# Causal pooling, layer norms and a top-4 mixture of 32 experts

A Trainium2 kernel in Tile, and a series of changes to it. Each change is traced through the code, then its result is given.

The prologue loads `x` transposed and pools it over four windows. It then normalises, routes each of 256 tokens to four of 32 experts with TensorE, VectorE and ScalarE, and records gates and slot places in SBUF. The main loop walks the experts in pairs: TensorE gathers up to 64 tokens per expert with a 0/1 matrix and multiplies by `w1`. `swiglu` runs on ScalarE and VectorE around TensorE transposes, and TensorE multiplies by `w2` and scatters the result back with gate weights. Sums collect in `acc` in SBUF; for the last pairs they collect in four PSUM banks `z`, which are normalised in `store`, and, if any expert has more than 64 tokens, a `tc.If` adds the tokens past the first 64 to `acc` and stores again. Weights stream through four `wpool` slots, PSUM tiles share eight one-bank slots by tag, and semaphores derived from tile accesses order the engines, with `issue_after` fixing issue order on one engine.

## The inputs

The reference program's inputs, by name, type and shape:

~~~text
x: float32 [1, 256, 1024]
meta_tokens: float32 [16, 1024]
pool_w: float32 [1, 4, 256, 256]
pool_scale: float32 [1, 1024]
attn_w_in: float32 [0, 1024, 3088]
attn_b_f: float32 [0, 16]
attn_w_out: float32 [0, 1024, 1024]
ln_g: float32 [1, 2, 1024]
ln_b: float32 [1, 2, 1024]
router_w: float32 [1, 1024, 32]
router_b: float32 [1, 32]
w1: float32 [1, 32, 1024, 2048]
b1: float32 [1, 32, 2048]
w2: float32 [1, 32, 1024, 1024]
b2: float32 [1, 32, 1024]
~~~

## The kernel

This version passes the check below.

~~~python
from contextlib import ExitStack
import concourse.bass as bass
import concourse.tile as tile
from concourse import mybir
from concourse.bass import ds
from concourse.masks import make_identity
from concourse._compat import with_exitstack
F32 = mybir.dt.float32
BF16 = mybir.dt.bfloat16
I32 = mybir.dt.int32
U32 = mybir.dt.uint32
AF = mybir.ActivationFunctionType
ALU = mybir.AluOpType
AX = mybir.AxisListType
P = 128
D = 1024
SEQ = 256
NT = SEQ // P
N_META = 16
WINDOWS = (2, 4, 8, 16)
G = len(WINDOWS)
GD = D // G
E = 32
K = 4
CAP = 64
KC = D // P
LIMIT = 7.0
SWIGLU_ALPHA = 1.702
DN_ALPHA = 2.0 ** 0.25
EPS = 1e-5
W_BUFS = 4
WARM = 4
REST = 8
LEN = N_META + SEQ
AUX = 5 * KC + E + KC * E
@with_exitstack
def moe_trunk(ctx: ExitStack, tc: tile.TileContext, x, pool_w, aux_in, b1_in, w1, w2, w2_last, b2, out):
    nc = tc.nc
    const = ctx.enter_context(tc.tile_pool(name="const", bufs=1))
    small = ctx.enter_context(tc.tile_pool(name="small", bufs=2))
    mid = ctx.enter_context(tc.tile_pool(name="mid", bufs=2))
    wpool = ctx.enter_context(tc.tile_pool(name="wpool", bufs=W_BUFS))
    psum = ctx.enter_context(tc.tile_pool(name="psum", bufs=1, space=bass.MemoryType.PSUM))
    def bank(tag, bufs):
        return psum.tile([P, 512], F32, tag=tag, name=f"ps_{tag}", bufs=bufs)
    def bank_h():
        return bank("h", 2)
    turns = [0, 0]
    def bank_t(i=None):
        if i is None:
            i = turns[0] = 1 - turns[0]
        return bank(f"t{i}", 1)
    def bank_y():
        return bank("y", 1)
    def bank_o(i=None):
        if i is None:
            i = turns[1] = (turns[1] + 1) % 3
        return bank(f"o{i}", 1)
    ident = const.tile([P, P], F32, name="ident")
    make_identity(nc, ident)
    slots = const.tile([P, CAP], F32, name="slots")
    eids = const.tile([P, E], F32, name="eids")
    ones_f = const.tile([P, P], F32, name="ones_f")
    nc.vector.memset(ones_f, 1.0)
    eps_in = const.tile([P, 1], F32, name="eps_in")
    nc.vector.memset(eps_in, EPS / DN_ALPHA ** 2)
    eps_out = const.tile([P, 1], F32, name="eps_out")
    nc.vector.memset(eps_out, EPS)
    root = const.tile([P, 1], F32, name="root")
    ones_b = const.tile([P, P], BF16, name="ones_b")
    nc.vector.memset(ones_b, 1.0)
    before = const.tile([P, P], BF16, name="before")
    h = const.tile([P, NT, D], F32, name="h")
    b2r = const.tile([E + 1, D], F32, name="b2r")
    aux = const.tile([P, AUX], F32, name="aux")
    b1 = const.tile([P, 2 * KC * E], F32, name="b1")
    psT, g0T, b0T, g1T, b1nT = (aux[:, i * KC:(i + 1) * KC] for i in range(5))
    rb = aux[:, 5 * KC:5 * KC + E]
    rw = aux[:, 5 * KC + E:].rearrange("p (k e) -> p k e", e=E)
    b1T = b1.rearrange("p (c e u) -> p c e u", c=KC, u=2)
    gates = const.tile([P, NT, E], F32, name="gates")
    place = const.tile([P, NT, E], F32, name="place")
    over = const.tile([1, 1], I32, name="over")
    def spread(row, i, p):
        for k in range(4):
            spread.last = nc.tensor.matmul(p[:, k * P:(k + 1) * P], rhs=ident, start=True, stop=True,
                                           lhsT=row[:, 4 * i + k:4 * i + k + 1].to_broadcast([P, P]))
        return p
    def columns():
        return [mid.tile([P, KC // 2, 2 * CAP], F32, tag=f"xg{i}", name=f"xg{i}") for i in range(2)]
    def stats(st, z, i):
        nc.vector.bn_stats(st[:, i, :], z[i])
    def moments(z, mv, st=None):
        if st is None:
            st = small.tile([P, 2, 6], F32, name="ln_st")
            for i in range(2):
                stats(st, z, i)
        nc.vector.bn_aggr(mv, st)
    def rstd(mv, eps):
        v = small.tile([P, NT], F32, name="ln_v")
        y = small.tile([P, NT], F32, name="ln_y")
        a = small.tile([P, NT], F32, name="ln_a")
        rstd.root = nc.scalar.activation(a, mv[:, :, 1], AF.Sqrt, bias=eps)
        nc.vector.tensor_scalar(v, mv[:, :, 1], eps, -0.5, op0=ALU.add, op1=ALU.mult)
        nc.vector.reciprocal(y, a)
        nc.vector.tensor_mul(a, y, y)
        nc.vector.tensor_mul(a, a, v)
        nc.vector.scalar_tensor_tensor(y, a, 1.5, y, op0=ALU.add, op1=ALU.mult)
        return y
    def halves(t):
        return [t[:, i:i + 512] for i in range(0, D, 512)]
    def dispatch(places, d):
        for t in range(NT):
            nc.vector.tensor_tensor(d[:, t], slots.unsqueeze(1).to_broadcast([P, 2, CAP]),
                                    places[:, t].unsqueeze(2).to_broadcast([P, 2, CAP]), op=ALU.is_equal)
    def gather(d, xg, banks):
        n = KC // len(banks)
        for b, bank_b in enumerate(banks):
            p = bank_b()
            for k in range(b * n, (b + 1) * n):
                for t in range(NT):
                    nc.tensor.matmul(p[:, (k % n) * P:(k % n + 1) * P], lhsT=h[:, t, k * P:(k + 1) * P],
                                     rhs=d[:, t].rearrange("p i s -> p (i s)"), start=(t == 0), stop=(t == NT - 1))
            for k in range(b * n, (b + 1) * n):
                pk = p[:, (k % n) * P:(k % n + 1) * P]
                if k < 4:
                    gx = nc.scalar.activation(xg[0][:, k, :], pk, AF.Identity, scale=g0T[:, k:k + 1],
                                              bias=b0T[:, k:k + 1])
                else:
                    nc.vector.tensor_scalar(xg[1][:, k - 4, :], pk, g0T[:, k:k + 1], b0T[:, k:k + 1],
                                            op0=ALU.mult, op1=ALU.add)
        return gx
    g1_b = const.tile([P, D], F32, name="g1_b")
    b1_b = const.tile([P, D], F32, name="b1_b")
    xg0 = columns()
    d0 = mid.tile([P, NT, 2, CAP], F32, tag="disp", name="d0")
    with tc.tile_pool(name="pro", bufs=1) as pro:
        xT = pro.tile([P, KC, LEN], F32, name="xT")
        zT = xT[:, :, N_META:]
        pw = pro.tile([P, G, 2, GD], F32, name="pw")
        xv = x.rearrange("p (k s) -> p k s", k=KC)
        pv = pool_w.rearrange("p (g c d) -> p g c d", g=G, c=2)
        nc.sync.dma_start(out=aux, in_=aux_in)
        for i in (1, 0):
            nc.sync.dma_start(out=xT[:, 4 * i:4 * i + 4], in_=xv[:, 4 * i:4 * i + 4])
            nc.sync.dma_start(out=pw[:, 2 * i:2 * i + 2], in_=pv[:, 2 * i:2 * i + 2])
        nc.sync.dma_start(out=b1, in_=b1_in)
        nc.scalar.dma_start(out=b2r, in_=b2)
        diff = pro.tile([P, P], F32, name="diff")
        nc.gpsimd.iota(diff, pattern=[[1, P]], base=0, channel_multiplier=-1, allow_small_or_imprecise_dtypes=True)
        nc.gpsimd.iota(slots, pattern=[[1, CAP]], base=0, channel_multiplier=0, allow_small_or_imprecise_dtypes=True)
        nc.gpsimd.iota(eids, pattern=[[1, E]], base=0, channel_multiplier=0, allow_small_or_imprecise_dtypes=True)
        nc.vector.tensor_scalar(before, diff, 0.0, None, op0=ALU.is_gt)
        def warm(n, p):
            for _ in range(n):
                w = nc.tensor.matmul(p, lhsT=ones_f, rhs=ones_f.unsqueeze(1).to_broadcast([P, 4, P]),
                                     start=True, stop=True)
            return w
        w = warm(WARM, bank_t())
        nc.scalar.activation(root, eps_in, AF.Sqrt)
        rg = pro.tile([P, KC, 2 * E], F32, name="rg")
        minus = pro.tile([P, P], F32, name="minus")
        nc.vector.memset(minus, -1.0)
        nc.vector.tensor_tensor(rg[:, :, :E], rw, g0T.unsqueeze(2).to_broadcast([P, KC, E]), op=ALU.mult)
        nc.vector.tensor_tensor(rg[:, :, E:], rw, b0T.unsqueeze(2).to_broadcast([P, KC, E]), op=ALU.mult)
        pc = bank_y()
        with tc.issue_after(w.ins):
            for k in range(KC):
                w = nc.tensor.matmul(pc[:, :2 * E], lhsT=minus, rhs=rg[:, k, :], start=(k == 0), stop=(k == KC - 1))
        with tc.issue_after(w.ins):
            warm(2, bank_t())
        cg = pro.tile([P, 2 * E], F32, name="cg")
        nc.scalar.copy(cg, pc[:, :2 * E])
        psc = pro.tile([P, KC], F32, name="psc")
        for g, wd in enumerate(WINDOWS):
            nc.scalar.mul(psc[:, 2 * g:2 * g + 2], psT[:, 2 * g:2 * g + 2], 1.0 / (wd * DN_ALPHA))
        uT = pro.tile([P, G, 2, SEQ], F32, name="uT")
        def pool(g):
            wd = WINDOWS[g]
            v = xT[:, 2 * g:2 * g + 2]
            n, s = 1, v
            while 2 * n < wd:
                s2 = pro.tile([P, 2, LEN], F32, tag=f"s{n % 3}", name="s2")
                nc.vector.tensor_tensor(s2[:, :, 2 * n - 1:], s[:, :, 2 * n - 1:], s[:, :, n - 1:LEN - n], op=ALU.add)
                s, n = s2, 2 * n
            o, lo = uT[:, g], N_META
            if wd == 2:
                nc.vector.tensor_tensor(o, v[:, :, lo - 1:LEN - 1], v[:, :, lo:], op=ALU.subtract)
            else:
                nc.vector.tensor_tensor(o, s[:, :, lo:], s[:, :, lo - n:LEN - n], op=ALU.add)
                nc.vector.scalar_tensor_tensor(o, v[:, :, lo:], -float(wd), o, op0=ALU.mult, op1=ALU.add)
        def mix(g, p):
            for c2 in range(2):
                for c in range(2):
                    nc.tensor.matmul(p[:, c2 * SEQ:(c2 + 1) * SEQ], lhsT=pw[:, g, c, c2 * P:(c2 + 1) * P],
                                     rhs=uT[:, g, c, :], start=(c == 0), stop=(c == 1))
        def sum_up(g, p):
            for c2 in range(2):
                k = 2 * g + c2
                nc.vector.scalar_tensor_tensor(zT[:, k], p[:, c2 * SEQ:(c2 + 1) * SEQ], psc[:, k:k + 1], zT[:, k],
                                               op0=ALU.mult, op1=ALU.add)
        pz = {g: b() for g, b in ((3, bank_h), (2, bank_h), (1, lambda: bank_o(2)), (0, bank_y))}
        for g in (3, 2, 1, 0):
            pool(g)
            mix(g, pz[g])
            if g == 1:
                sum_up(3, pz[3])
        for g in (2, 1, 0):
            sum_up(g, pz[g])
        nc.vector.tensor_sub(cg[:, E:], rb, cg[:, E:])
        zs = [[bank_t() for _ in range(NT)], [bank_o(t) for t in range(NT)]]
        mv = pro.tile([P, NT, 2], F32, name="mv")
        sts = [pro.tile([P, 2, 6], F32, name=f"st{t}") for t in range(NT)]
        def turn(i):
            for t in range(NT):
                for k in range(4):
                    nc.tensor.transpose(zs[i][t][:, k * P:(k + 1) * P], zT[:, 4 * i + k, t * P:(t + 1) * P], ident)
                nc.vector.bn_stats(sts[t][:, i, :], zs[i][t])
        turn(1)
        pls = [bank_h() for _ in range(NT)]
        for t in range(NT):
            for k in range(4, KC):
                nc.tensor.matmul(pls[t][:, :E], lhsT=zT[:, k, t * P:(t + 1) * P], rhs=rg[:, k, :E],
                                 start=(k == 4), stop=False)
        turn(0)
        for t in range(NT):
            for k in range(4):
                nc.tensor.matmul(pls[t][:, :E], lhsT=zT[:, k, t * P:(t + 1) * P], rhs=rg[:, k, :E],
                                 start=False, stop=(k == 3))
        for t in range(NT):
            nc.vector.bn_aggr(mv[:, t, :], sts[t])
        rs = rstd(mv, eps_in)
        nmr = pro.tile([P, NT], F32, name="nmr")
        nc.vector.scalar_tensor_tensor(nmr, mv[:, :, 0], -1.0, rs, op0=ALU.mult, op1=ALU.mult)
        logits = pro.tile([P, NT, E], F32, name="logits")
        top_v = pro.tile([P, NT, 8], F32, name="top_v")
        top_i = pro.tile([P, NT, 8], U32, name="top_i")
        top_f = pro.tile([P, NT, 8], F32, name="top_f")
        neg = pro.tile([P, NT], F32, name="neg")
        ex = pro.tile([P, NT, K], F32, name="ex")
        exs = pro.tile([P, NT], F32, name="exs")
        eq = pro.tile([P, NT, K, E], F32, name="eq")
        mask = pro.tile([P, NT, E], F32, name="mask")
        mask_b = pro.tile([P, NT, E], BF16, name="mask_b")
        for t in range(NT):
            nc.vector.scalar_tensor_tensor(logits[:, t, :], cg[:, :E], mv[:, t, 0:1], pls[t][:, :E],
                                           op0=ALU.mult, op1=ALU.add)
            nc.vector.scalar_tensor_tensor(logits[:, t, :], logits[:, t, :], rs[:, t:t + 1], cg[:, E:],
                                           op0=ALU.mult, op1=ALU.add)
        for i in range(2):
            for t in range(NT):
                nc.scalar.activation(h[:, t, i * 512:(i + 1) * 512], zs[i][t], AF.Identity,
                                     scale=rs[:, t:t + 1], bias=nmr[:, t:t + 1])
        def last_row(row, dst):
            for i in range(2):
                nc.scalar.copy(dst[:, i * 512:(i + 1) * 512], spread(row, i, bank_y()))
        last_row(g1T, g1_b)
        with tc.issue_after(spread.last.ins):
            warm(1, bank_o(2))
        for t in range(NT):
            nc.vector.max(top_v[:, t, :], logits[:, t, :])
            nc.vector.max_index(top_i[:, t, :], top_v[:, t, :], logits[:, t, :])
        nc.vector.tensor_copy(top_f, top_i)
        for t in range(NT):
            nc.vector.tensor_tensor(eq[:, t], eids.unsqueeze(1).to_broadcast([P, K, E]),
                                    top_f[:, t, :K].unsqueeze(2).to_broadcast([P, K, E]), op=ALU.is_equal)
            nc.vector.tensor_reduce(mask[:, t, :], eq[:, t].rearrange("p k e -> p e k"), axis=AX.X, op=ALU.add)
        nc.vector.tensor_copy(mask_b, mask)
        pp = bank_o(2)
        nc.tensor.matmul(pp[:, 0:E], lhsT=before, rhs=mask_b[:, 0, :], start=True, stop=True)
        nc.tensor.matmul(pp[:, E:2 * E], lhsT=before, rhs=mask_b[:, 1, :], start=True, stop=False)
        nc.tensor.matmul(pp[:, E:2 * E], lhsT=ones_b, rhs=mask_b[:, 0, :], start=False, stop=True)
        nc.tensor.matmul(pp[0:1, 2 * E:3 * E], lhsT=ones_b[:, 0:1], rhs=mask_b[:, 0, :], start=True, stop=False)
        nc.tensor.matmul(pp[0:1, 2 * E:3 * E], lhsT=ones_b[:, 0:1], rhs=mask_b[:, 1, :], start=False, stop=True)
        nc.vector.scalar_tensor_tensor(place, pp[:, :2 * E].rearrange("p (t e) -> p t e", t=NT), 1.0, mask,
                                       op0=ALU.add, op1=ALU.mult)
        nc.vector.tensor_scalar_add(place, place, -1.0)
        dispatch(place[:, :, 0:2], d0)
        gx = gather(d0, xg0, (bank_t, bank_t, bank_o, bank_o))
        nc.vector.tensor_scalar_mul(neg, top_v[:, :, 0], -1.0)
        with tc.issue_after(gx.ins):
            for t in range(NT):
                nc.scalar.activation(ex[:, t, :], top_v[:, t, :K], AF.Exp, bias=neg[:, t:t + 1],
                                     accum_out=exs[:, t:t + 1])
        nc.vector.reciprocal(exs, exs)
        for t in range(NT):
            nc.vector.tensor_scalar_mul(ex[:, t, :], ex[:, t, :], exs[:, t:t + 1])
            nc.vector.tensor_mul(eq[:, t], eq[:, t], ex[:, t, :].unsqueeze(2).to_broadcast([P, K, E]))
            nc.vector.tensor_reduce(gates[:, t, :], eq[:, t].rearrange("p k e -> p e k"), axis=AX.X, op=ALU.add)
        most = small.tile([1, 1], F32, name="most")
        nc.vector.tensor_reduce(most, pp[0:1, 2 * E:3 * E], axis=AX.X, op=ALU.max)
        nc.vector.tensor_copy(over, most)
    work = ctx.enter_context(tc.tile_pool(name="work", bufs=1))
    acc = work.tile([P, NT, D], F32, name="acc")
    def load_w1(src, pieces=((0, 4), (0, 4))):
        v = src.rearrange("(i p j) f -> i p j f", p=P, j=4)
        ts = []
        for i, js in enumerate(pieces):
            wt = wpool.tile([P, 4, 2 * D], F32, tag="w", name="w1t")
            for j, j2 in zip(js, js[1:]):
                nc.sync.dma_start(out=wt[:, j:j2], in_=v[i][:, j:j2])
            ts.append(wt)
        return lambda k: ts[k // 4][:, k % 4, :]
    def load_w2(src, js=(0, KC)):
        v = src.rearrange("(p j) f -> p j f", j=KC)
        wt = wpool.tile([P, KC, D], F32, tag="w", name="w2t")
        for j, j2 in zip(js, js[1:]):
            nc.sync.dma_start(out=wt[:, j:j2], in_=v[:, j:j2])
        return lambda k: wt[:, k, :].rearrange("p (c o s) -> p o c s", c=2, o=2)
    def load_w2_halves():
        ts = wpool.tile([P, 2, KC, 512], F32, tag="w", name="w2h")
        for c, pieces in enumerate(((0, 4, 8), (0, 4, 6, 8))):
            for k, k2 in zip(pieces, pieces[1:]):
                nc.sync.dma_start(out=ts[:, c, k:k2], in_=w2_last[c, :, k:k2])
        return [ts[:, c] for c in range(2)]
    def dispatched(places):
        d = mid.tile([P, NT, 2, CAP], F32, tag="disp", name="disp")
        dispatch(places, d)
        return d
    def slot_rows(d, gate):
        dg = work.tile([P, NT, 2, CAP], F32, tag="dg", name="dg", bufs=1)
        nc.vector.tensor_mul(dg, d, gate.unsqueeze(3).to_broadcast([P, NT, 2, CAP]))
        s = work.tile([P, 2, SEQ], F32, tag="srow", name="srow", bufs=2)
        p = bank_t()
        for t in range(NT):
            nc.tensor.transpose(p[:, t * P:(t + 1) * P], dg[:, t].rearrange("p i s -> p (i s)"), ident)
        nc.scalar.copy(s[:, 0], p[:, :SEQ])
        nc.scalar.copy(s[:CAP, 1], p[CAP:, :SEQ])
        nc.scalar.copy(s[CAP:, 1], p[:CAP, :SEQ])
        return s
    def mlp_in(xcols, w1k):
        ph = [bank_h() for _ in range(2)]
        for k in range(KC):
            wk = w1k(k)
            for u in range(2):
                for hf in range(2):
                    last[k // 4] = nc.tensor.matmul(ph[u][hf * CAP:(hf + 1) * CAP], lhsT=xcols(k),
                                                    rhs=wk[:, u * D + hf * 512:u * D + (hf + 1) * 512],
                                                    start=(k == 0), stop=(k == KC - 1))
        return ph
    def swiglu(ph, bias, banks=(bank_t, bank_t)):
        pre = []
        for u in range(2):
            hs = work.tile([P, 512], F32, tag="hs", name="hs", bufs=3)
            nc.scalar.copy(hs, ph[u])
            pt = banks[u]()
            for j in range(4):
                nc.tensor.transpose(pt[:, j * P:(j + 1) * P], hs[:, j * P:(j + 1) * P], ident)
            a = work.tile([P, KC, CAP], F32, tag=f"a{u}", name=f"a{u}", bufs=1)
            nc.vector.tensor_add(a, pt.rearrange("p (c s) -> p c s", s=CAP),
                                 bias[:, :, u].unsqueeze(2).to_broadcast([P, KC, CAP]))
            pre.append(a)
        gate, up = pre
        nc.vector.tensor_scalar_min(gate, gate, LIMIT)
        sig = work.tile([P, KC, CAP], F32, tag="sig", name="sig", bufs=1)
        nc.scalar.activation(sig, gate, AF.Sigmoid, scale=SWIGLU_ALPHA)
        nc.vector.tensor_scalar(up, up, LIMIT, -LIMIT, op0=ALU.min, op1=ALU.max)
        nc.vector.tensor_mul(gate, gate, sig)
        act = work.tile([P, KC, CAP], F32, tag="act", name="act", bufs=2)
        nc.vector.scalar_tensor_tensor(act.rearrange("p c s -> p (c s)"), up.rearrange("p c s -> p (c s)"), 1.0,
                                       gate.rearrange("p c s -> p (c s)"), op0=ALU.add, op1=ALU.mult)
        return act
    def rows_of(o, i):
        r = (o ^ i) * CAP
        return slice(r, r + CAP)
    def out_evac(py, y, cols, i):
        for o in range(2):
            r = rows_of(o, i)
            if o:
                nc.scalar.copy(y[r, o, cols], py[o])
            else:
                nc.vector.tensor_copy(y[r, o, cols], py[o])
    def mlp_out(act, w2k, y, i, to=bank_y):
        p = to()
        py = [p[rows_of(o, i)] for o in range(2)]
        for n in range(KC):
            hf, j = divmod(n, 4)
            wk = w2k(n)
            for o in range(2):
                nc.tensor.matmul(py[o], lhsT=act[:, 2 * j + hf, :], rhs=wk[:, o],
                                 start=(n == 0), stop=(n == KC - 1))
        out_evac(py, y, slice(0, 512), i)
    def mlp_out_half(py, act, wt, ks):
        for n in ks:
            hf, j = divmod(n, 4)
            for o in range(2):
                nc.tensor.matmul(py[o], lhsT=act[:, 2 * j + hf, :], rhs=wt[:, n, o * 256:(o + 1) * 256],
                                 start=(n == 0), stop=(n == KC - 1))
    def outputs():
        return work.tile([P, 2, 512], F32, tag="y", name="y", bufs=2)
    def combine(y, s, first=False):
        for t in range(NT):
            for o in range(2):
                p = bank_o()
                nc.tensor.matmul(p, lhsT=s[:, o, t * P:(t + 1) * P], rhs=y[:, o, :], start=True, stop=True)
                a = acc[:, t, :].rearrange("p (c o s) -> p o c s", c=2, o=2)[:, o]
                pv = p.rearrange("p (c s) -> p c s", c=2)
                if first:
                    nc.vector.tensor_copy(a, pv)
                else:
                    nc.vector.tensor_add(a, a, pv)
    def add_rest():
        for i in range(2):
            sl = slice(i * 512, (i + 1) * 512)
            p = spread(g0T, i, bank_o())
            for t in range(NT):
                r = work.tile([P, 512], F32, tag="hs", name="rest", bufs=3)
                nc.vector.tensor_mul(r, h[:, t, sl], p)
                nc.vector.scalar_tensor_tensor(acc[:, t, sl], r, DN_ALPHA, acc[:, t, sl], op0=ALU.mult, op1=ALU.add)
        p = bank_o()
        for t in range(NT):
            nc.tensor.transpose(p[:E, t * P:(t + 1) * P], gates[:, t, :], ident)
        gT = work.tile([E + 1, SEQ], F32, name="gT")
        nc.vector.memset(gT[E:E + 1, :], DN_ALPHA)
        nc.scalar.copy(gT[:E], p[:E, :SEQ])
        for t in range(NT):
            for i in range(2):
                p = bank_o()
                sl = slice(i * 512, (i + 1) * 512)
                nc.tensor.matmul(p, lhsT=gT[:, t * P:(t + 1) * P], rhs=b2r[:, sl], start=True, stop=True)
                nc.vector.tensor_add(acc[:, t, sl], acc[:, t, sl], p)
    def store(z, g, b, sts=(None, None)):
        mv, os = small.tile([P, NT, 2], F32, name="ln_mv"), []
        for t in range(NT):
            moments(z[t], mv[:, t, :], sts[t])
            os.append([o.rearrange("p k s -> p (k s)") for o in columns()])
        rs = rstd(mv, eps_out)
        for t in range(NT):
            for i in range(2):
                nc.vector.scalar_tensor_tensor(os[t][i], z[t][i], mv[:, t, 0:1], halves(g)[i],
                                               op0=ALU.subtract, op1=ALU.mult)
        for t in range(NT):
            for i in range(2):
                nc.vector.scalar_tensor_tensor(os[t][i], os[t][i], rs[:, t:t + 1], halves(b)[i],
                                               op0=ALU.mult, op1=ALU.add)
                nc.sync.dma_start(out=out[t * P:(t + 1) * P, i * 512:(i + 1) * 512], in_=os[t][i])
    def overflow():
        with tc.For_i(0, E, 1) as e:
            pe = work.tile([P, NT, 2], F32, tag="pe", name="pe", bufs=2)
            ge = work.tile([P, NT, 2], F32, tag="ge", name="ge", bufs=2)
            be = work.tile([P, KC, 1, 2], F32, tag="be", name="be", bufs=2)
            nc.vector.tensor_copy(pe[:, :, 0:1], place[:, :, ds(e, 1)])
            nc.vector.tensor_scalar_add(pe[:, :, 1:2], place[:, :, ds(e, 1)], -float(CAP))
            for i in range(2):
                nc.vector.tensor_copy(ge[:, :, i:i + 1], gates[:, :, ds(e, 1)])
            nc.vector.tensor_copy(be, b1T[:, :, ds(e, 1), :])
            w1k = load_w1(w1[ds(e, 1)].rearrange("e d f -> (e d) f"))
            w2k = load_w2(w2[ds(e, 1)].rearrange("e d f -> (e d) f"))
            for c in range(1, SEQ // CAP, 2):
                nc.vector.tensor_scalar_add(pe, pe, -float(CAP if c == 1 else 2 * CAP))
                d = dispatched(pe)
                xg = columns()
                gather(d, xg, (bank_o, bank_o))
                s = slot_rows(d, ge)
                y = outputs()
                for i in range(2):
                    ph = mlp_in(lambda k: xg[k // 4][:, k % 4, i * CAP:(i + 1) * CAP], w1k)
                    mlp_out(swiglu(ph, be[:, :, 0, :]), w2k, y, i)
                combine(y, s)
    pairs, acts, w2s, last = {}, {}, {}, [None, None]
    def prepare(pair):
        d = dispatched(place[:, :, 2 * pair:2 * pair + 2])
        s = slot_rows(d, gates[:, :, 2 * pair:2 * pair + 2])
        xg = columns()
        gather(d, xg, (bank_o, bank_o))
        pairs[pair] = s, outputs(), xg
    def finish(e, to=bank_y):
        pair, i = divmod(e, 2)
        mlp_out(acts[e], w2s[e], pairs[pair][1], i, to)
    pairs[0] = None, None, xg0
    z = []
    def onto(y, s, c, last=False):
        for t in range(NT):
            for o in range(2):
                nc.tensor.matmul(z[t][c][:, o * 256:(o + 1) * 256], lhsT=s[:, o, t * P:(t + 1) * P],
                                 rhs=y[:, o, c * 256:(c + 1) * 256], start=False, stop=last and o == 1,
                                 skip_group_check=True)
    for e in range(E):
        pair, i = divmod(e, 2)
        js = (0, 4) if e < E - 5 else (0, 2, 4)
        w1k = load_w1(w1[e], (js, js if e < E - 1 else (0, 2, 3, 4)))
        for x in range(max(e - 1, 0), e + (e == E - 3)):
            if e <= E - 3:
                w2s[x] = load_w2(w2[x], [2 * j for j in js])
        if i == 0:
            xg = pairs[pair][-1]
        ph = mlp_in(lambda k: xg[k // 4][:, k % 4, i * CAP:(i + 1) * CAP], w1k)
        if e == 0:
            with tc.issue_after(last[1].ins):
                pairs[0] = slot_rows(d0, gates[:, :, 0:2]), outputs(), xg0
        elif e <= E - 3:
            if i and pair:
                s, y, _ = pairs[pair - 1]
                with tc.issue_after(last[0].ins):
                    combine(y, s, pair == 1)
            finish(e - 1)
        acts[e] = swiglu(ph, b1T[:, :, e, :], (bank_t, bank_t) if e < E - 2 else (lambda: bank_t(0), bank_y))
        if e == E - 1:
            nc.scalar.activation(root, acts[e][:, 0, 0:1], AF.Sqrt, scale=0.0, bias=eps_out)
        if i and e + 1 < E:
            prepare(pair + 1)
        if e == REST:
            with tc.issue_after(last[1].ins):
                add_rest()
        if e == REST + 4:
            with tc.issue_after(last[1].ins):
                last_row(b1nT, b1_b)
        if e == E - 3:
            finish(e, lambda: bank_t(0))
            s, y, _ = pairs[pair]
            z += [[bank_o(), bank_o()], [bank_o(), bank_t(1)]]
            for t in range(NT):
                for c in range(2):
                    nc.tensor.matmul(z[t][c], lhsT=ident, rhs=acc[:, t, c * 512:(c + 1) * 512], start=True, stop=False,
                                     skip_group_check=True)
            for c in range(2):
                onto(y, s, c)
    s, y, _ = pairs[E // 2 - 1]
    mlp_out(acts[E - 2], load_w2(w2[E - 2], (0, 2, 4, 6, 8)), y, 0, bank_h)
    wts = load_w2_halves()
    sts = [small.tile([P, 2, 6], F32, name="ln_st") for _ in range(NT)]
    pys = []
    for c in range(2):
        p = (bank_h, bank_y)[c]()
        pys.append([p[rows_of(o, 1), :256] for o in range(2)])
    def close(c):
        out_evac(pys[c], y, slice(c * 256, (c + 1) * 256), 1)
        onto(y, s, c, True)
        for t in range(NT):
            stats(sts[t], z[t], c)
    mlp_out_half(pys[0], acts[E - 1], wts[0], range(KC))
    mlp_out_half(pys[1], acts[E - 1], wts[1], range(4))
    close(0)
    mlp_out_half(pys[1], acts[E - 1], wts[1], range(4, KC))
    close(1)
    store(z, g1_b, b1_b, sts)
    with tc.issue_after(rstd.root.ins):
        for t in range(NT):
            for c in range(2):
                nc.scalar.copy(acc[:, t, c * 512:(c + 1) * 512], z[t][c])
    n_over = nc.values_load(over[0:1, 0:1], min_val=0, max_val=SEQ)
    with tc.If(n_over > CAP):
        overflow()
        store([halves(acc[:, t, :]) for t in range(NT)], g1_b, b1_b)
def kernel(**inputs):
    import numpy as np
    import concourse.bacc as bacc
    from concourse.bass_utils import run_bass_kernel_spmd
    f = {n: np.asarray(a) for n, a in inputs.items()}
    pw = f["pool_w"].reshape(G, 2, P, GD).transpose(2, 0, 1, 3).reshape(P, -1)
    b1t = f["b1"].reshape(E, 2, 2, 4, P).transpose(4, 3, 2, 0, 1).reshape(P, -1)
    aux = [f["pool_scale"].reshape(KC, P).T, f["ln_g"].reshape(2, KC, P)[0].T, f["ln_b"].reshape(2, KC, P)[0].T,
           f["ln_g"].reshape(2, KC, P)[1].T, f["ln_b"].reshape(2, KC, P)[1].T,
           np.broadcast_to(f["router_b"].reshape(1, E), (P, E)),
           f["router_w"].reshape(KC, P, E).transpose(1, 0, 2).reshape(P, -1)]
    x = np.concatenate([f["meta_tokens"], f["x"].reshape(SEQ, D)])
    laid = {
        "x": x.T.reshape(KC, P, LEN).transpose(1, 0, 2).reshape(P, -1),
        "pool_w": pw,
        "aux": np.concatenate(aux, axis=1),
        "b1": b1t,
        "w1": f["w1"].reshape(E, KC // 4, 4, P, 2 * D).transpose(0, 1, 3, 2, 4).reshape(E, D, 2 * D),
        "w2": f["w2"].reshape(E, KC, P, D).transpose(0, 2, 1, 3).reshape(E, D, D),
        "w2_last": f["w2"].reshape(E, KC, P, 2, 512)[-1].transpose(2, 1, 0, 3),
        "b2": np.concatenate([f["b2"].reshape(E, D), f["ln_b"].reshape(2, D)[:1]]),
    }
    nc = bacc.Bacc("TRN2", target_bir_lowering=False, num_devices=1)
    arrays, args = {}, []
    for name, a in laid.items():
        a = np.ascontiguousarray(a)
        arrays[f"in_{name}"] = a
        args.append(nc.dram_tensor(f"in_{name}", a.shape, mybir.dt.from_np(a.dtype), kind="ExternalInput").ap())
    args.append(nc.dram_tensor("out", (SEQ, D), F32, kind="ExternalOutput").ap())
    with tile.TileContext(nc) as tc:
        moe_trunk(tc, *args)
    r = run_bass_kernel_spmd(nc, [arrays], core_ids=[0])
    return r.results[0]["out"].reshape(1, SEQ, D)
~~~

## The check

Each version is built for the chip and then run in the instruction-level simulator with its race detector on. The run must end, and the outputs must be finite and agree with the reference within bounds. A version can fail by a data race (a PSUM bank conflict among them), a semaphore race, a deadlock, NaN or inf, wrong values, a read of memory that it has not written, or a refusal by the build. The simulator fills memory that was never written with NaN and refuses most reads of bytes that still belong to an earlier tile. Tile gives a tile its slot at its first write; tiles of one tag take their slots in the order in which the code first writes them, while other ready work may be reordered; a deadlock over slots is found when the kernel is built.

## Change 1, to the kernel above

This one passes the check and is taken as given; a later change starts from it.

~~~diff
--- before.py
+++ after.py
@@ -384,8 +384,9 @@
         for n in ks:
             hf, j = divmod(n, 4)
             for o in range(2):
-                nc.tensor.matmul(py[o], lhsT=act[:, 2 * j + hf, :], rhs=wt[:, n, o * 256:(o + 1) * 256],
-                                 start=(n == 0), stop=(n == KC - 1))
+                w = nc.tensor.matmul(py[o], lhsT=act[:, 2 * j + hf, :], rhs=wt[:, n, o * 256:(o + 1) * 256],
+                                     start=(n == 0), stop=(n == KC - 1))
+        return w
     def outputs():
         return work.tile([P, 2, 512], F32, tag="y", name="y", bufs=2)
     def combine(y, s, first=False):
~~~

## Change 2, on top of change 1

~~~diff
--- before.py
+++ after.py
@@ -420,21 +420,23 @@
                 sl = slice(i * 512, (i + 1) * 512)
                 nc.tensor.matmul(p, lhsT=gT[:, t * P:(t + 1) * P], rhs=b2r[:, sl], start=True, stop=True)
                 nc.vector.tensor_add(acc[:, t, sl], acc[:, t, sl], p)
-    def store(z, g, b, sts=(None, None)):
+    def store(z, sts):
         mv, os = small.tile([P, NT, 2], F32, name="ln_mv"), []
         for t in range(NT):
-            moments(z[t], mv[:, t, :], sts[t])
+            nc.vector.bn_aggr(mv[:, t, :], sts[t])
             os.append([o.rearrange("p k s -> p (k s)") for o in columns()])
         rs = rstd(mv, eps_out)
-        for t in range(NT):
-            for i in range(2):
-                nc.vector.scalar_tensor_tensor(os[t][i], z[t][i], mv[:, t, 0:1], halves(g)[i],
+        def apart(v):
+            return v.rearrange("p (c s) -> p c s", c=2)
+        for t in range(NT):
+            for o in range(2):
+                nc.vector.scalar_tensor_tensor(apart(os[t][o]), z[t][o], mv[:, t, 0:1], by_tile(g1_b)[:, o],
                                                op0=ALU.subtract, op1=ALU.mult)
         for t in range(NT):
-            for i in range(2):
-                nc.vector.scalar_tensor_tensor(os[t][i], os[t][i], rs[:, t:t + 1], halves(b)[i],
+            for o in range(2):
+                nc.vector.scalar_tensor_tensor(apart(os[t][o]), apart(os[t][o]), rs[:, t:t + 1], by_tile(b1_b)[:, o],
                                                op0=ALU.mult, op1=ALU.add)
-                nc.sync.dma_start(out=out[t * P:(t + 1) * P, i * 512:(i + 1) * 512], in_=os[t][i])
+                nc.sync.dma_start(out=out[t * P:(t + 1) * P, o * 512:(o + 1) * 512], in_=os[t][o])
     def overflow():
         with tc.For_i(0, E, 1) as e:
             pe = work.tile([P, NT, 2], F32, tag="pe", name="pe", bufs=2)
@@ -470,19 +472,21 @@
         mlp_out(acts[e], w2s[e], pairs[pair][1], i, to)
     pairs[0] = None, None, xg0
     z = []
-    def onto(y, s, c, last=False):
-        for t in range(NT):
-            for o in range(2):
-                nc.tensor.matmul(z[t][c][:, o * 256:(o + 1) * 256], lhsT=s[:, o, t * P:(t + 1) * P],
-                                 rhs=y[:, o, c * 256:(c + 1) * 256], start=False, stop=last and o == 1,
-                                 skip_group_check=True)
+    def by_tile(v):
+        return v.rearrange("p (c o s) -> p o c s", c=2, o=2)
+    def onto(y, s, cols, i=None, last=False):
+        for t in range(NT):
+            for o in range(2):
+                r, v = (slice(0, P), o) if i is None else (rows_of(o, 0), o ^ i)
+                w = nc.tensor.matmul(z[t][o][:, cols], lhsT=s[r, v, t * P:(t + 1) * P], rhs=y[r, o, cols],
+                                     start=False, stop=last, skip_group_check=True)
+        return w
     for e in range(E):
         pair, i = divmod(e, 2)
-        js = (0, 4) if e < E - 5 else (0, 2, 4)
-        w1k = load_w1(w1[e], (js, js if e < E - 1 else (0, 2, 3, 4)))
+        w1k = load_w1(w1[e], ((0, 4), (0, 4) if e < E - 1 else (0, 2, 3, 4)))
         for x in range(max(e - 1, 0), e + (e == E - 3)):
             if e <= E - 3:
-                w2s[x] = load_w2(w2[x], [2 * j for j in js])
+                w2s[x] = load_w2(w2[x])
         if i == 0:
             xg = pairs[pair][-1]
         ph = mlp_in(lambda k: xg[k // 4][:, k % 4, i * CAP:(i + 1) * CAP], w1k)
@@ -511,38 +515,50 @@
             s, y, _ = pairs[pair]
             z += [[bank_o(), bank_o()], [bank_o(), bank_t(1)]]
             for t in range(NT):
-                for c in range(2):
-                    nc.tensor.matmul(z[t][c], lhsT=ident, rhs=acc[:, t, c * 512:(c + 1) * 512], start=True, stop=False,
+                for o in range(2):
+                    nc.tensor.matmul(z[t][o], lhsT=ident, rhs=by_tile(acc[:, t])[:, o], start=True, stop=False,
                                      skip_group_check=True)
-            for c in range(2):
-                onto(y, s, c)
+            onto(y, s, slice(0, 512))
     s, y, _ = pairs[E // 2 - 1]
     mlp_out(acts[E - 2], load_w2(w2[E - 2], (0, 2, 4, 6, 8)), y, 0, bank_h)
     wts = load_w2_halves()
-    sts = [small.tile([P, 2, 6], F32, name="ln_st") for _ in range(NT)]
+    y1 = outputs()
+    sts = [small.tile([P, 4, 6], F32, name="ln_st") for _ in range(NT)]
     pys = []
     for c in range(2):
         p = (bank_h, bank_y)[c]()
-        pys.append([p[rows_of(o, 1), :256] for o in range(2)])
+        pys.append([p[rows_of(o, 0), :256] for o in range(2)])
     def close(c):
-        out_evac(pys[c], y, slice(c * 256, (c + 1) * 256), 1)
-        onto(y, s, c, True)
-        for t in range(NT):
-            stats(sts[t], z[t], c)
-    mlp_out_half(pys[0], acts[E - 1], wts[0], range(KC))
-    mlp_out_half(pys[1], acts[E - 1], wts[1], range(4))
-    close(0)
-    mlp_out_half(pys[1], acts[E - 1], wts[1], range(4, KC))
+        cols = slice(c * 256, (c + 1) * 256)
+        out_evac(pys[c], y1, cols, 0)
+        w = onto(y1, s, cols, 1, c == 1)
+        for t in range(NT):
+            for o in range(2):
+                nc.vector.bn_stats(sts[t][:, 2 * c + o, :], z[t][o][:, cols])
+        return w
+    w = mlp_out_half(pys[0], acts[E - 1], wts[0], range(KC))
+    with tc.issue_after(w.ins):
+        w = onto(y, s, slice(0, 512), 0)
+    with tc.issue_after(w.ins):
+        w = mlp_out_half(pys[1], acts[E - 1], wts[1], range(4))
+    with tc.issue_after(w.ins):
+        w = close(0)
+    with tc.issue_after(w.ins):
+        mlp_out_half(pys[1], acts[E - 1], wts[1], range(4, KC))
     close(1)
-    store(z, g1_b, b1_b, sts)
+    store([[z[t][o].rearrange("p (c s) -> p c s", c=2) for o in range(2)] for t in range(NT)], sts)
     with tc.issue_after(rstd.root.ins):
         for t in range(NT):
-            for c in range(2):
-                nc.scalar.copy(acc[:, t, c * 512:(c + 1) * 512], z[t][c])
+            for o in range(2):
+                nc.scalar.copy(by_tile(acc[:, t])[:, o], z[t][o].rearrange("p (c s) -> p c s", c=2))
     n_over = nc.values_load(over[0:1, 0:1], min_val=0, max_val=SEQ)
     with tc.If(n_over > CAP):
         overflow()
-        store([halves(acc[:, t, :]) for t in range(NT)], g1_b, b1_b)
+        sts = [small.tile([P, 2, 6], F32, name="ln_st2") for _ in range(NT)]
+        for t in range(NT):
+            for i in range(2):
+                nc.vector.bn_stats(sts[t][:, i, :], acc[:, t, i * 512:(i + 1) * 512])
+        store([[by_tile(acc[:, t])[:, o] for o in range(2)] for t in range(NT)], sts)
 def kernel(**inputs):
     import numpy as np
     import concourse.bacc as bacc
@@ -575,4 +591,4 @@
     with tile.TileContext(nc) as tc:
         moe_trunk(tc, *args)
     r = run_bass_kernel_spmd(nc, [arrays], core_ids=[0])
-    return r.results[0]["out"].reshape(1, SEQ, D)
+    return r.results[0]["out"].reshape(SEQ, 2, 2, 256).transpose(0, 2, 1, 3).reshape(1, SEQ, D)
~~~

The change lays `z` and the output out by `o`, splits the last pair's `onto` by expert through a new `y1`, orders the tail with `issue_after`, and restores column order on the host. Two things are to be checked: whether `s[r, v]` and `y[r, o, cols]` hold the same expert's slots, and whether `z`, `store` and the host transpose agree on column order.

`slot_rows` puts expert i of the pair in row half i of `s[:, 0]` and swaps the halves in `s[:, 1]`, so half b of `s[:, v]` holds expert b ^ v. `mlp_out` writes expert 30 to half o of `y[:, o]`, and `out_evac(pys[c], y1, cols, 0)` writes expert 31 to half o of `y1[:, o]`. With rows `rows_of(o, 0)` and `v` equal to `o ^ i`, `s[r, v]` holds expert i, which matches `y` for i = 0 and `y1` for i = 1. The unwritten halves of `y1` are never read, and `z[t][o]` takes half-height products from half o alone.

`by_tile(acc[:, t])[:, o]` seeds column c*512 + o*256 + s at c*256 + s of `z[t][o]`; `load_w2` and `w2_last` give `y[:, o]` that order. Groups `2 * c + o` fill all four of `sts[t]`. `store` reads `g1_b` and `b1_b` through `by_tile` and writes column o*512 + c*256 + s. The host's `transpose(0, 2, 1, 3)` swaps o and c back, so the orders agree.

Verdict: it passes the check.

Result: the version passed the check.

## Change 3, on top of change 2

~~~diff
--- before.py
+++ after.py
@@ -88,14 +88,6 @@
         return p
     def columns():
         return [mid.tile([P, KC // 2, 2 * CAP], F32, tag=f"xg{i}", name=f"xg{i}") for i in range(2)]
-    def stats(st, z, i):
-        nc.vector.bn_stats(st[:, i, :], z[i])
-    def moments(z, mv, st=None):
-        if st is None:
-            st = small.tile([P, 2, 6], F32, name="ln_st")
-            for i in range(2):
-                stats(st, z, i)
-        nc.vector.bn_aggr(mv, st)
     def rstd(mv, eps):
         v = small.tile([P, NT], F32, name="ln_v")
         y = small.tile([P, NT], F32, name="ln_y")
@@ -107,8 +99,6 @@
         nc.vector.tensor_mul(a, a, v)
         nc.vector.scalar_tensor_tensor(y, a, 1.5, y, op0=ALU.add, op1=ALU.mult)
         return y
-    def halves(t):
-        return [t[:, i:i + 512] for i in range(0, D, 512)]
     def dispatch(places, d):
         for t in range(NT):
             nc.vector.tensor_tensor(d[:, t], slots.unsqueeze(1).to_broadcast([P, 2, CAP]),
@@ -309,7 +299,7 @@
         return lambda k: wt[:, k, :].rearrange("p (c o s) -> p o c s", c=2, o=2)
     def load_w2_halves():
         ts = wpool.tile([P, 2, KC, 512], F32, tag="w", name="w2h")
-        for c, pieces in enumerate(((0, 4, 8), (0, 4, 6, 8))):
+        for c, pieces in enumerate(((0, 4, 8), (0, 4, 6, 7, 8))):
             for k, k2 in zip(pieces, pieces[1:]):
                 nc.sync.dma_start(out=ts[:, c, k:k2], in_=w2_last[c, :, k:k2])
         return [ts[:, c] for c in range(2)]
@@ -317,11 +307,11 @@
         d = mid.tile([P, NT, 2, CAP], F32, tag="disp", name="disp")
         dispatch(places, d)
         return d
-    def slot_rows(d, gate):
+    def slot_rows(d, gate, to=bank_t):
         dg = work.tile([P, NT, 2, CAP], F32, tag="dg", name="dg", bufs=1)
         nc.vector.tensor_mul(dg, d, gate.unsqueeze(3).to_broadcast([P, NT, 2, CAP]))
         s = work.tile([P, 2, SEQ], F32, tag="srow", name="srow", bufs=2)
-        p = bank_t()
+        p = to()
         for t in range(NT):
             nc.tensor.transpose(p[:, t * P:(t + 1) * P], dg[:, t].rearrange("p i s -> p (i s)"), ident)
         nc.scalar.copy(s[:, 0], p[:, :SEQ])
@@ -461,17 +451,19 @@
                     mlp_out(swiglu(ph, be[:, :, 0, :]), w2k, y, i)
                 combine(y, s)
     pairs, acts, w2s, last = {}, {}, {}, [None, None]
-    def prepare(pair):
+    def prepare(pair, to=bank_t, banks=(bank_o, bank_o)):
         d = dispatched(place[:, :, 2 * pair:2 * pair + 2])
-        s = slot_rows(d, gates[:, :, 2 * pair:2 * pair + 2])
+        s = slot_rows(d, gates[:, :, 2 * pair:2 * pair + 2], to)
         xg = columns()
-        gather(d, xg, (bank_o, bank_o))
+        gather(d, xg, banks)
         pairs[pair] = s, outputs(), xg
     def finish(e, to=bank_y):
         pair, i = divmod(e, 2)
         mlp_out(acts[e], w2s[e], pairs[pair][1], i, to)
     pairs[0] = None, None, xg0
     z = []
+    def t0():
+        return bank_t(0)
     def by_tile(v):
         return v.rearrange("p (c o s) -> p o c s", c=2, o=2)
     def onto(y, s, cols, i=None, last=False):
@@ -483,7 +475,7 @@
         return w
     for e in range(E):
         pair, i = divmod(e, 2)
-        w1k = load_w1(w1[e], ((0, 4), (0, 4) if e < E - 1 else (0, 2, 3, 4)))
+        w1k = load_w1(w1[e], ((0, 4), (0, 4)) if e < E - 1 else ((0, 2, 4), (0, 2, 3, 4)))
         for x in range(max(e - 1, 0), e + (e == E - 3)):
             if e <= E - 3:
                 w2s[x] = load_w2(w2[x])
@@ -493,16 +485,28 @@
         if e == 0:
             with tc.issue_after(last[1].ins):
                 pairs[0] = slot_rows(d0, gates[:, :, 0:2]), outputs(), xg0
-        elif e <= E - 3:
-            if i and pair:
-                s, y, _ = pairs[pair - 1]
-                with tc.issue_after(last[0].ins):
-                    combine(y, s, pair == 1)
+        elif e < E - 3 and i and pair:
+            s, y, _ = pairs[pair - 1]
+            with tc.issue_after(last[0].ins):
+                combine(y, s, pair == 1)
+        elif e == E - 3:
+            s, y, _ = pairs[pair - 1]
+            with tc.issue_after(last[0].ins):
+                onto(y, s, slice(0, 512))
+        if e == E - 4:
+            z += [[bank_o(), bank_o()], [bank_o(), bank_t(1)]]
+            for t in range(NT):
+                for o in range(2):
+                    nc.tensor.matmul(z[t][o], lhsT=ident, rhs=by_tile(acc[:, t])[:, o], start=True, stop=False,
+                                     skip_group_check=True)
+        if 0 < e < E - 4:
             finish(e - 1)
-        acts[e] = swiglu(ph, b1T[:, :, e, :], (bank_t, bank_t) if e < E - 2 else (lambda: bank_t(0), bank_y))
+        acts[e] = swiglu(ph, b1T[:, :, e, :], (bank_t, bank_t) if e < E - 4 else (t0, bank_y))
+        if E - 4 <= e < E - 2:
+            finish(e - 1)
         if e == E - 1:
             nc.scalar.activation(root, acts[e][:, 0, 0:1], AF.Sqrt, scale=0.0, bias=eps_out)
-        if i and e + 1 < E:
+        if i and e < E - 3:
             prepare(pair + 1)
         if e == REST:
             with tc.issue_after(last[1].ins):
@@ -511,13 +515,9 @@
             with tc.issue_after(last[1].ins):
                 last_row(b1nT, b1_b)
         if e == E - 3:
-            finish(e, lambda: bank_t(0))
+            prepare(pair + 1, t0, (bank_h, bank_h))
+            finish(e, t0)
             s, y, _ = pairs[pair]
-            z += [[bank_o(), bank_o()], [bank_o(), bank_t(1)]]
-            for t in range(NT):
-                for o in range(2):
-                    nc.tensor.matmul(z[t][o], lhsT=ident, rhs=by_tile(acc[:, t])[:, o], start=True, stop=False,
-                                     skip_group_check=True)
             onto(y, s, slice(0, 512))
     s, y, _ = pairs[E // 2 - 1]
     mlp_out(acts[E - 2], load_w2(w2[E - 2], (0, 2, 4, 6, 8)), y, 0, bank_h)
@@ -525,9 +525,10 @@
     y1 = outputs()
     sts = [small.tile([P, 4, 6], F32, name="ln_st") for _ in range(NT)]
     pys = []
+    ps = [bank_h()]
+    ps += [ps[0], bank_y(), t0()]
     for c in range(2):
-        p = (bank_h, bank_y)[c]()
-        pys.append([p[rows_of(o, 0), :256] for o in range(2)])
+        pys.append([ps[2 * c + o][rows_of(o, 0), :256] for o in range(2)])
     def close(c):
         cols = slice(c * 256, (c + 1) * 256)
         out_evac(pys[c], y1, cols, 0)
@@ -536,9 +537,11 @@
             for o in range(2):
                 nc.vector.bn_stats(sts[t][:, 2 * c + o, :], z[t][o][:, cols])
         return w
-    w = mlp_out_half(pys[0], acts[E - 1], wts[0], range(KC))
+    w = mlp_out_half(pys[0], acts[E - 1], wts[0], range(4))
     with tc.issue_after(w.ins):
         w = onto(y, s, slice(0, 512), 0)
+    with tc.issue_after(w.ins):
+        w = mlp_out_half(pys[0], acts[E - 1], wts[0], range(4, KC))
     with tc.issue_after(w.ins):
         w = mlp_out_half(pys[1], acts[E - 1], wts[1], range(4))
     with tc.issue_after(w.ins):
~~~

The change seeds `z` one expert earlier, adds the last three pairs through `onto`, moves late PSUM tiles to other banks, and reorders the tail. Two things are to be checked: whether each pair reaches `z` exactly once, through `acc` before the seeding or through `onto` after it, and whether no later tile needs the `bank_o` banks or `bank_t(1)` while `z` holds them.

`combine` runs at odd `e` from 3 to 27 on `pairs[pair - 1]`, so pairs 0 to 12 are in `acc` when `e == E - 4`, 28, seeds `z`. At 29 the first `onto` adds pair 13, whose experts 26 and 27 were finished at `e` = 27 and 28. Then `finish(e - 1)` and `finish(e, t0)` complete experts 28 and 29, and the second `onto` adds pair 14. The tail adds expert 30 over 512 columns and expert 31 in two slices of 256. All 16 pairs arrive once.

Three calls of `bank_o()` in a row give three different tags, and `bank_t(1)` is the fourth bank of `z`. After the seeding `mlp_in` uses `bank_h`, `swiglu` uses `(t0, bank_y)`, and `finish` uses `bank_y` or `t0`. `prepare` gets `t0` and `(bank_h, bank_h)`, whose gathers fill 4 × 128 columns per bank. The tail takes `bank_h`, `bank_y` and `t0`, and `t0` always passes 0. `overflow` needs the `z` banks only after `z` has been copied to `acc`. Before that copy no tile waits for a held bank.

Verdict: it passes the check.

Result: the version passed the check.

## Change 4, on top of change 2

~~~diff
--- before.py
+++ after.py
@@ -88,14 +88,6 @@
         return p
     def columns():
         return [mid.tile([P, KC // 2, 2 * CAP], F32, tag=f"xg{i}", name=f"xg{i}") for i in range(2)]
-    def stats(st, z, i):
-        nc.vector.bn_stats(st[:, i, :], z[i])
-    def moments(z, mv, st=None):
-        if st is None:
-            st = small.tile([P, 2, 6], F32, name="ln_st")
-            for i in range(2):
-                stats(st, z, i)
-        nc.vector.bn_aggr(mv, st)
     def rstd(mv, eps):
         v = small.tile([P, NT], F32, name="ln_v")
         y = small.tile([P, NT], F32, name="ln_y")
@@ -107,8 +99,6 @@
         nc.vector.tensor_mul(a, a, v)
         nc.vector.scalar_tensor_tensor(y, a, 1.5, y, op0=ALU.add, op1=ALU.mult)
         return y
-    def halves(t):
-        return [t[:, i:i + 512] for i in range(0, D, 512)]
     def dispatch(places, d):
         for t in range(NT):
             nc.vector.tensor_tensor(d[:, t], slots.unsqueeze(1).to_broadcast([P, 2, CAP]),
@@ -477,8 +467,8 @@
     def onto(y, s, cols, i=None, last=False):
         for t in range(NT):
             for o in range(2):
-                r, v = (slice(0, P), o) if i is None else (rows_of(o, 0), o ^ i)
-                w = nc.tensor.matmul(z[t][o][:, cols], lhsT=s[r, v, t * P:(t + 1) * P], rhs=y[r, o, cols],
+                r = slice(0, P) if i is None else rows_of(o, i)
+                w = nc.tensor.matmul(z[t][o][:, cols], lhsT=s[r, o, t * P:(t + 1) * P], rhs=y[r, o, cols],
                                      start=False, stop=last, skip_group_check=True)
         return w
     for e in range(E):
@@ -522,23 +512,21 @@
     s, y, _ = pairs[E // 2 - 1]
     mlp_out(acts[E - 2], load_w2(w2[E - 2], (0, 2, 4, 6, 8)), y, 0, bank_h)
     wts = load_w2_halves()
-    y1 = outputs()
     sts = [small.tile([P, 4, 6], F32, name="ln_st") for _ in range(NT)]
     pys = []
     for c in range(2):
         p = (bank_h, bank_y)[c]()
-        pys.append([p[rows_of(o, 0), :256] for o in range(2)])
+        pys.append([p[rows_of(o, 1), :256] for o in range(2)])
     def close(c):
         cols = slice(c * 256, (c + 1) * 256)
-        out_evac(pys[c], y1, cols, 0)
-        w = onto(y1, s, cols, 1, c == 1)
+        out_evac(pys[c], y, cols, 1)
+        w = onto(y, s, cols, 1, c == 1)
         for t in range(NT):
             for o in range(2):
                 nc.vector.bn_stats(sts[t][:, 2 * c + o, :], z[t][o][:, cols])
         return w
-    w = mlp_out_half(pys[0], acts[E - 1], wts[0], range(KC))
-    with tc.issue_after(w.ins):
-        w = onto(y, s, slice(0, 512), 0)
+    mlp_out_half(pys[0], acts[E - 1], wts[0], range(KC))
+    w = onto(y, s, slice(0, 512), 0)
     with tc.issue_after(w.ins):
         w = mlp_out_half(pys[1], acts[E - 1], wts[1], range(4))
     with tc.issue_after(w.ins):
~~~

The change drops `y1`, puts the last expert's rows into `y`, selects rows in `onto` by `rows_of(o, i)`, and removes one `issue_after` and three helpers. Two things are to be checked: whether `s[r, o]` and `y[r, o, cols]` name the same expert's slots for both `i`, and whether `close` writes only rows of `y` outside those that `onto` reads for expert `E - 2`.

By `slot_rows`, half b of `s[:, o]` holds expert b ^ o, so `s[r, o]` on half o ^ i holds expert i. `mlp_out` puts expert 30 on half o of `y[:, o]`, and `out_evac(pys[c], y, cols, 1)` puts expert 31 on half o ^ 1. The experts agree, and `close` writes no row that `onto` reads for expert 30. Both places hold.

What decides is the row half that feeds each bank. `z[1][1]`, the `bank_t(1)` tile, takes rows 64 to 127 for i = 0 and rows 0 to 63 for i = 1: two row tiles of one mode writing 512 and 256 columns on all 128 partitions. The Trainium skill, page "PSUM — Partial Sum Buffer", says different row tiles may not access one bank at once and leaves the synchronisation to software. In `close(0)` the i = 1 product waits for `out_evac`, hence for the `pys[0]` matmuls, none of which depends on `z`. `issue_after` fixes issue order only. Nothing waits for the last product of `onto(y, s, slice(0, 512), 0)`, which the code puts after those matmuls, so the two writes race.

Verdict: it fails with a data race.

Result: the version failed with a data race.

~~~text
PsumBankConflict: PSUM bank conflict (core 0): PE WRITE(ps_t1_3719) and the earlier PE WRITE(ps_t1_3719) both use PSUM bank 0, partitions 0-31, and nothing orders them: the earlier instruction is PE instruction #2251 and engine PE is only synchronized with PE instructions through #2250. PSUM collision: two Tensor Engine matmuls from different row tiles (stationary operands at SBUF partitions 64 and 0, tiling mode 64x128) write the same PSUM bank quadrant (partitions 0-127 and 0-127) without ordering. The PE array runs different row tiles of one tiling mode concurrently; on trn2 this is NRT error 1004 (PSUM_COLLISION) at 4 or more fp32 columns per matmul and silently wrong sums at 1-2 columns. Order the two with a semaphore wait, or put them on different banks. (neuron-cc's scheduler fences such pairs, in a pass concourse does not run; Tile serializes the accesses to each PSUM bank.)
[cut]
~~~

## Change 5, to the kernel above

~~~diff
--- before.py
+++ after.py
@@ -518,7 +518,7 @@
     s, y, _ = pairs[E // 2 - 1]
     mlp_out(acts[E - 2], load_w2(w2[E - 2], (0, 2, 4, 6, 8)), y, 0, bank_h)
     wts = load_w2_halves()
-    sts = [small.tile([P, 2, 6], F32, name="ln_st") for _ in range(NT)]
+    sts = [small.tile([P, 4, 6], F32, name="ln_st") for _ in range(NT)]
     pys = []
     for c in range(2):
         p = (bank_h, bank_y)[c]()
~~~

The change widens the two `sts` tiles of the tail from two to four groups of six statistics. Two things are to be checked: whether every group of `sts[t]` that `bn_aggr` reads in `moments` has been written by `stats`, and whether the tag that `ln_st` shares with the two-group tile in `moments` serves both shapes.

`close(c)` runs for c = 0 and c = 1 and calls `stats(sts[t], z[t], c)`, whose one instruction is `nc.vector.bn_stats(st[:, i, :], z[i])` with i = c. So each `sts[t]` gets groups 0 and 1, 12 of its 24 values per partition, and no line writes groups 2 and 3. `store(z, g1_b, b1_b, sts)` passes `sts[t]` to `moments`. There `st` is not None, so the filling loop is skipped and `nc.vector.bn_aggr(mv, st)` takes the whole [128, 4, 6] tile. The read of `ln_st` for t = 0 covers two groups that were never written, and the simulator refuses it.

The tile in `moments` is [P, 2, 6], 48 bytes per partition, and the tail's is now 96. Slots of a shared tag are sized to the largest tile, so both shapes fit the two slots of `small`, and this place holds. On a chip the aggregate would take in whatever those 48 bytes held, and mean and variance could be wrong.

Verdict: it reads memory that it has not written, or goes out of bounds.

Result: the version read memory that it had not written, or went out of bounds.

~~~text
RuntimeError: Attempt to read data for sbuf tensor ln_st_3904 (id: 446) accessed memory that's partially uninitialized
~~~
